# A change to a kernel

A Trainium2 kernel in raw Bass for eight cores. Each change is traced through the code before it is run; then its result is given, and at the end why.

## The inputs

From the reference program:

~~~python
D_MODEL = 1024
BATCH = 16
SEQ = 2048
DEPTH = 1
MLA_HEADS = 8
MLA_Q_RANK = 384
MLA_KV_RANK = 256
MLA_NOPE = 64
MLA_ROPE = 32
MLA_V = 64
MLA_WIDTH = MLA_HEADS * MLA_V
ROPE_THETA = 10000.0
Q_BLOCK = 128
GLA_HEADS = 4
GLA_HEAD_K = 64
GLA_HEAD_V = 128
GLA_DK = GLA_HEADS * GLA_HEAD_K
GLA_DV = GLA_HEADS * GLA_HEAD_V
GLA_GATE_RANK = 16
GLA_GATE_NORMALIZER = 16.0
GLA_CHUNK = 64
PLE_DIM = 256
EPS = 1e-6
IN_SPLITS = (
    MLA_Q_RANK,
    MLA_KV_RANK,
    MLA_ROPE,
    MLA_WIDTH,
    GLA_DK,
    GLA_DK,
    GLA_DV,
    GLA_GATE_RANK,
    GLA_DV,
    D_MODEL,
    D_MODEL,
)
IN_WIDTH = sum(IN_SPLITS)
def setup_inputs(seed: int = 0) -> dict:
    key = jax.random.key(seed)
    ks = jax.random.split(key, 24)
    f32 = jnp.float32
    def w(k, shape, fan_in):
        return jax.random.normal(k, shape, f32) * (fan_in ** -0.5)
    def gain(k, shape):
        return 1.0 + 0.02 * jax.random.normal(k, shape, f32)
    x = jax.random.normal(ks[0], (BATCH, SEQ, D_MODEL), f32)
    p = jax.random.normal(ks[1], (DEPTH, BATCH, SEQ, PLE_DIM), f32)
    offs = jax.random.randint(ks[2], (BATCH, 1), 0, 4096, dtype=jnp.int32)
    positions = offs + jnp.arange(SEQ, dtype=jnp.int32)[None, :]
    return {
        'x': x,
        'p': p,
        'positions': positions,
        'norm_in_g': gain(ks[3], (DEPTH, D_MODEL)),
        'w_in': w(ks[4], (DEPTH, D_MODEL, IN_WIDTH), D_MODEL),
        'q_norm_g': gain(ks[5], (DEPTH, MLA_Q_RANK)),
        'w_uq': w(ks[6], (DEPTH, MLA_Q_RANK, MLA_HEADS * (MLA_NOPE + MLA_ROPE)), MLA_Q_RANK),
        'kv_norm_g': gain(ks[7], (DEPTH, MLA_KV_RANK)),
        'w_ukv': w(ks[8], (DEPTH, MLA_KV_RANK, MLA_HEADS * (MLA_NOPE + MLA_V)), MLA_KV_RANK),
        'w_gk_up': w(ks[9], (DEPTH, GLA_GATE_RANK, GLA_DK), GLA_GATE_RANK),
        'b_gk': 0.1 * jax.random.normal(ks[10], (DEPTH, GLA_DK), f32),
        'gla_norm_g': gain(ks[11], (DEPTH, GLA_HEAD_V)),
        'w_mla_br': w(ks[12], (DEPTH, MLA_WIDTH, D_MODEL), MLA_WIDTH),
        'w_gla_br': w(ks[13], (DEPTH, GLA_DV, D_MODEL), GLA_DV),
        'w_out': w(ks[14], (DEPTH, D_MODEL, D_MODEL), D_MODEL),
        'w_ple': w(ks[15], (DEPTH, PLE_DIM, D_MODEL), PLE_DIM),
        'ple_norm_g': gain(ks[16], (DEPTH, D_MODEL)),
        'ple_gate_norm_g': gain(ks[17], (DEPTH, D_MODEL)),
        'w_ple_gate': w(ks[18], (DEPTH, D_MODEL, D_MODEL), D_MODEL),
        'final_norm_g': gain(ks[19], (D_MODEL,)),
    }
~~~

## The kernel

This version passes the check below. Parts that the changes do not touch are left out, as marked.

~~~python
import contextlib
import numpy as np
import concourse.bass as bass
import concourse.mybir as mybir
from concourse.bass_utils import run_bass_kernel_spmd
F32 = mybir.dt.float32
BF16 = mybir.dt.bfloat16
I32 = mybir.dt.int32
AF = mybir.ActivationFunctionType
ALU = mybir.AluOpType
NCORES = 8
SEQ = 2048
D = 1024
# ... lines 14 to 19 left out
    def mark(self, *key, by=1):
        self.total += by
        self.values[key] = self.total
        return self.sem, by
    def at(self, *key):
        return self.sem, self.known[key] if self.known is not None else 1
def _program(known):
# ... lines 27 to 30 left out
    pin = din("p", [2 * SEQ, 256])
# ... lines 32 to 54 left out
    def signal(name):
        if name not in signals:
            sem = top.enter_context(nc.semaphore("s_" + name))
            signals[name] = Signal(sem, None if known is None else known[0][name])
        return signals[name]
# ... lines 60 to 64 left out
    with top:
# ... lines 66 to 71 left out
        ident = sb(top, "ident", [128, 128], BF16)
# ... lines 73 to 75 left out
        big = top.enter_context(nc.psum_tensor("ps", [128, 8, 512], F32))
        ps = [big[:, b, :] for b in range(8)]
        tpv = ps[0].bitcast(BF16)
        kchunks = lambda w: w.rearrange("(c p) n -> p c n", p=128)
        wi = kchunks(w_in)
        SCALE = float(96 ** -0.5)
        cst_in, gc_in = signal("cst_in"), signal("gc_in")
        const_ready = signal("const_ready")
        with nc.Block() as block:
# ... lines 85 to 91 left out
            def _(dve):
                dve.wait_ge(*cst_in.at(0))
                dve.tensor_copy(out=ident[:], in_=cst[:, C_ID:C_ID + 128]).then_inc(*const_ready.mark("ident"))
                for h in range(4):
                    dve.tensor_copy(out=tri[:, h, :], in_=cst[:, C_TRI:C_TRI + 128]).then_inc(*const_ready.mark("tri", h))
                dve.wait_ge(*const_ready.at("ident"))
                dve.tensor_scalar(out=never, in0=cst[:, C_TRI:C_TRI + 128], scalar1=-1.0, scalar2=1e9,
                                  op0=ALU.add, op1=ALU.mult).then_inc(*const_ready.mark("never"))
# ... lines 100 to 111 left out
        def pass_M(wreg, g_early):
# ... lines 113 to 153 left out
            with contextlib.ExitStack() as st_:
# ... lines 155 to 163 left out
                late = h_first[:].rearrange("p c n -> p (c n)").bitcast(F32)
                xt = [sb(st_, "xt%d" % i, [128, D], F32) for i in range(2)] + [late[:, 0:D], late[:, D:2 * D]]
# ... lines 166 to 182 left out
                st = sb(st_, "stM", [128, 12], F32)
                powc = sb(st_, "powcM", [128, 2], F32)
                w_at = {n: signal("M_in_" + n) for n in ("wMa", "wMb", "wkr", "wuq", "wkk", "wkv", "gin")}
                x_in = [signal("M_x_in%d" % i) for i in range(4)]
# ... lines 187 to 193 left out
                turned, hT_full = signal("M_turned"), signal("M_hT_full")
# ... lines 195 to 222 left out
                def tensor(pe):
                    rot = [0]
                    free = {b: [] for b in range(8)}
                    def hold(b, *until):
                        for sem, v in free[b]:
                            pe.wait_ge(sem, v)
                        free[b] = list(until)
# ... lines 230 to 243 left out
                    def unit(b, u):
                        kind, c = u
                        if kind == "T":
# ... lines 247 to 249 left out
                            for k in range(8):
                                ins = pe.transpose(out=tp[:, k * 128:(k + 1) * 128], in_=hn[c][:, k * 128:(k + 1) * 128], identity=ident[:])
                                if k == 7:
                                    ins.then_inc(*turned.mark(b, c))
# ... lines 254 to 355 left out
                def sync(sp):
                    def load(b, t):
                        if b:
                            sp.wait_ge(*normed.at(b - 1, t))
                        tok = 512 * b + 128 * t
                        sp.dma_start(out=xt[t][:, :], in_=x[tok:tok + 128, :]).then_inc(*x_in[t].mark(b, t, by=16))
# ... lines 362 to 402 left out
                def gpsimd(pool):
                    def norm(b, t):
# ... lines 405 to 407 left out
                        pool.tensor_tensor(out=st[:, 4 + t:5 + t], in0=st[:, t:t + 1], in1=powc[:, 0:1], op=ALU.add).then_inc(*ms_eps.mark(b, t))
                        pool.wait_ge(*ms_eps.at(b, t))
                        pool.tensor_tensor(out=st[:, 8 + t:9 + t], in0=st[:, 4 + t:5 + t], in1=powc[:, 1:2], op=ALU.pow).then_inc(*rstd.mark(b, t))
                    def after(b, u):
                        if next_tile(b, u) is not None and b + 1 < 8:
                            norm(b + 1, next_tile(b, u))
                        elif u == ("R", 0):
# ... lines 415 to 419 left out
                            pool.tensor_tensor(out=kr[32:48, :], in0=low[32:48, 2, :], in1=low[32:48, 3, :], op=ALU.add).then_inc(*kr_rot.mark(b, 1))
                            pool.wait_ge(*kr_rot.at(b, 1))
                        elif u == ("X", 1):
# ... lines 423 to 426 left out
                            pool.tensor_tensor(out=qr[:, 1, :], in0=low[:, 2, :], in1=low[:, 3, :], op=ALU.add).then_inc(*q_rot.mark(b, 1))
                    def pair_end(b, i):
                        pool.wait_ge(*den_rc.at(b, i))
                        pool.tensor_tensor(out=dn[:], in0=dn[:], in1=sg[b % 2][:, (1 + i) % 4, :], op=ALU.mult).then_inc(*den_sg.mark(b, i))
# ... lines 431 to 434 left out
                        pool.tensor_tensor(out=ua[:, i, :], in0=oc[:], in1=dn[:], op=ALU.mult).then_inc(*ua_done.mark(b, i))
# ... lines 436 to 466 left out
                def scalar(act):
                    def stats(b, t):
                        act.wait_ge(*x_in[t].at(b, t))
                        if b:
                            act.wait_ge(*turned.at(b - 1, t))
                            act.wait_ge(*rstd.at(b - 1, t))
                        act.activation(out=hn[t][:], in_=xt[t][:, :], func=AF.Square, scale=1.0 / 32,
                                       accum_out=st[:, t:t + 1]).then_inc(*sumsq.mark(b, t))
                    def angles(b):
# ... lines 476 to 478 left out
                        act.activation(out=cs[:], in_=cs[:], func=AF.Sin, scale=TWO_PI).then_inc(*trig.mark(b))
                    def after(b, u):
# ... lines 481 to 483 left out
                        if kind in ("L", "K"):
# ... lines 485 to 490 left out
                            act.activation(out=sq[:, n, :], in_=low[:, n, :], func=AF.Square).then_inc(*low_sq.mark(b, *u))
                        elif kind == "S":
# ... lines 493 to 497 left out
                            act.activation(out=rq[:], in_=ps[bank[b, u]][:], func=AF.Ln, scale=1.0 / (256 if c else 384), bias=EPS).then_inc(*low_ln.mark(b, c))
                            act.wait_ge(*low_ln.at(b, c))
                            act.activation(out=rq[:], in_=rq[:], func=AF.Exp, scale=-0.5).then_inc(*low_rs.mark(b, c))
# ... lines 501 to 509 left out
                    def pair_end(b, i):
# ... lines 511 to 516 left out
                        act.activation(out=dn[:], in_=dn[:], func=AF.Exp, scale=-1.0).then_inc(*den_rc.mark(b, i))
                    def weights(f):
# ... lines 519 to 523 left out
                        act.activation(out=pT[f % 3][:, :, c0:512], in_=big[:, score_bank(f):score_bank(f) + 2, c0:512], func=AF.Exp,
                                       scale=SCALE).then_inc(*prob.mark(f))
# ... lines 526 to 541 left out
                def vector(dve):
                    def norm(b, t):
# ... lines 544 to 546 left out
                        dve.scalar_tensor_tensor(out=hn[t][:], in0=xt[t][:, :], scalar=st[:, 8 + t:9 + t], in1=gin_bc[:],
                                                 op0=ALU.mult, op1=ALU.mult).then_inc(*normed.mark(b, t))
                    def angles(b):
# ... lines 550 to 553 left out
                        dve.tensor_scalar(out=rev, in0=posi[:], scalar1=freq, scalar2=None, op0=ALU.mult).then_inc(*ang.mark(b, 0))
                        whole = low[:, 1:3, :].bitcast(I32)
                        dve.tensor_scalar(out=whole[:, 0, :], in0=posi[:], scalar1=freq, scalar2=0.25, op0=ALU.mult, op1=ALU.add).then_inc(*ang.mark(b, 1))
                        dve.tensor_scalar(out=whole[:, 1, :], in0=posi[:], scalar1=freq, scalar2=None, op0=ALU.mult).then_inc(*ang.mark(b, 2))
                        dve.wait_ge(*ang.at(b, 1))
                        dve.scalar_tensor_tensor(out=cs[:, 0, :], in0=rev, scalar=0.25, in1=whole[:, 0, :], op0=ALU.add, op1=ALU.subtract).then_inc(*ang.mark(b, 3))
# ... lines 560 to 562 left out
                    def after(b, u):
                        kind, c = u
                        if kind == "T":
                            tp = ps[bank[b, u]].bitcast(BF16)
                            dve.wait_ge(*turned.at(b, c))
# ... lines 568 to 580 left out
                        elif kind == "S":
                            dve.wait_ge(*low_rs.at(b, c))
                            for k in range(2 if c else 3):
                                v = ("K" if c else "L", k)
                                dve.wait_ge(*low_sq.at(b, *v))
                                dve.scalar_tensor_tensor(out=(ckvn if c else cqn)[:, k, :], in0=low[:, low_slot(v), :],
                                                         scalar=gc[:, 3 * c + k:3 * c + k + 1], in1=rq[:],
                                                         op0=ALU.mult, op1=ALU.mult).then_inc(*low_n.mark(b, c, k))
                        elif kind == "R":
# ... lines 590 to 592 left out
                            dve.tensor_tensor(out=low[0:16, 0, :], in0=p1, in1=cs[0:16, 0, :], op=ALU.mult).then_inc(*kr_mul.mark(b, 0))
                            dve.tensor_tensor(out=low[32:48, 3, :], in0=p1, in1=cs[0:16, 1, :], op=ALU.mult).then_inc(*kr_mul.mark(b, 1))
                            dve.tensor_tensor(out=low[0:16, 1, :], in0=p2, in1=cs[32:48, 1, :], op=ALU.mult).then_inc(*kr_mul.mark(b, 2))
                            dve.tensor_tensor(out=low[32:48, 2, :], in0=p2, in1=cs[32:48, 0, :], op=ALU.mult).then_inc(*kr_mul.mark(b, 3))
# ... lines 597 to 599 left out
                        elif kind == "X":
                            dve.wait_ge(*kr_rot.at(b, 1))
                            for r, n in enumerate((2, 1) if c else (0, 3)):
                                dve.tensor_tensor(out=low[:, n, :], in0=ps[bank[b, u]][:], in1=cs[:, r, :], op=ALU.mult).then_inc(*q_mul.mark(b, 2 * c + r))
                        elif kind == "V":
# ... lines 605 to 637 left out
        def pass_G(wreg, pre, hu_first, g_early):
            wP, wo, wpg, wml, wgl_, wpl = pre
# ... lines 640 to 644 left out
            with contextlib.ExitStack() as st_:
                wG = wreg[:, 0:12288].rearrange("p (c n) -> p c n", c=8)
# ... lines 647 to 664 left out
                st = [sb(st_, "stG%d" % i, [128, 3, 4], F32) for i in range(2)]
                powg = sb(st_, "powg", [128, 2, 4], F32)
                w_at = {n: signal("G_in_" + n) for n in ("wP", "wo", "wpg", "wml", "wgl_", "wpl")}
# ... lines 668 to 689 left out
                def half(h):
# ... lines 691 to 695 left out
                def tensor(pe):
                    rot = [0]
                    free = {b: [] for b in range(8)}
                    def hold(b, *until):
                        for sem, v in free[b]:
                            pe.wait_ge(sem, v)
                        free[b] = list(until)
                    def take(name, *until):
                        b = rot[0] % 3
                        rot[0] += 1
                        hold(b, *until)
# ... lines 707 to 729 left out
                    def scores(n):
# ... lines 731 to 735 left out
                        hold(3, a_out.at(n))
                        hold(4, a_out.at(n))
                        for h in range(4):
                            ins = pe.matmul(ps[3 + h % 2][:, half(h)], lhsT=kt[u % 2][lanes(h), h // 2, cols], rhs=qt[u % 2][lanes(h), h // 2, cols],
                                            start=True, stop=True)
                        ins.then_inc(*a_ps.mark(n))
                    def turn_k(n):
                        u, t = n // 4, n % 4
                        tp = ps[take(("k", n), k_tok.at(n))].bitcast(BF16)
                        for p in range(2):
                            ins = pe.transpose(out=tp[:, 128 * p:128 * p + 128], in_=kt[u % 2][:, p, 128 * t:128 * t + 128], identity=ident[:])
                        ins.then_inc(*k_turn.mark(n))
                    def outputs(n):
# ... lines 749 to 756 left out
                        hold(5, o_n.at(n))
                        hold(6, o_n.at(n))
                        for h in range(4):
                            pe.matmul(ps[5 + h % 2][:, half(h)], lhsT=AT[n % 2][:, place(h), :], rhs=vs[u % 2][:, t, 128 * h:128 * h + 128], start=True, stop=False)
                            ins = pe.matmul(ps[5 + h % 2][:, half(h)], lhsT=qt[u % 2][lanes(h), h // 2, cols], rhs=Sb[u % 2][lanes(h), h // 2, :],
                                            start=False, stop=True)
                        ins.then_inc(*o_ps.mark(n))
                    def states(n):
                        u, t = n // 4, n % 4
                        pe.wait_ge(*k_tok.at(n))
                        hold(7, s_new.at(n))
                        for h in range(4):
                            ins = pe.matmul(ps[7][lanes(h), half(h)], lhsT=ktok[n % 2][:, 64 * h:64 * h + 64],
                                            rhs=vs[u % 2][:, t, 128 * h:128 * h + 128], start=True, stop=True)
                        ins.then_inc(*s_ps.mark(n))
                    def turn_o(n):
# ... lines 773 to 775 left out
                        for h in range(4):
                            ins = pe.transpose(out=tp[:, 128 * h:128 * h + 128], in_=on[n % 2][:, place(h), :], identity=ident[:])
# ... lines 778 to 801 left out
                def sync(sp):
                    def load(u):
                        b = ORDER[u]
                        if u >= 2:
                            sp.wait_ge(*proj_ps.at(u - 2, "G", 3))
                        sp.dma_start(out=gkl[u % 2][0:16, :], in_=gl[b]).then_inc(*l_in[u % 2].mark(u, by=16))
                        sp.dma_start(out=hTs[u % 2][:], in_=hu[b, :, 0:8, :]).then_inc(*h_in[u % 2].mark(u, by=16))
# ... lines 809 to 813 left out
                    load(1)
                    for u in range(8):
                        if u + 2 < 8:
                            load(u + 2)
                        store(u)
                        if u == 1:
                            sp.wait_ge(*u_out[0].at(0))
                            sp.dma_start(out=hu_first[:], in_=hu[0]).then_inc(*hu0_in.mark(0, by=16))
                def gpsimd(pool):
# ... lines 823 to 828 left out
                    pool.dma_start(out=wpl[:], in_=kchunks(w_ple)).then_inc(*w_at["wpl"].mark(0, by=16))
# ... lines 830 to 833 left out
                    for n in range(32):
# ... lines 835 to 838 left out
                        pool.tensor_tensor(out=st[c][:, 1, :], in0=st[c][:, 0, :], in1=powg[:, 0, :], op=ALU.add).then_inc(*o_eps.mark(n))
                        pool.wait_ge(*o_eps.at(n))
                        pool.tensor_tensor(out=st[c][:, 2, :], in0=st[c][:, 1, :], in1=powg[:, 1, :], op=ALU.pow).then_inc(*o_rs.mark(n))
                def scalar(act):
                    def after(u, w):
                        kind, c = w
                        if kind == "LG":
                            if u:
                                act.wait_ge(*summed.at(u - 1, 1))
                            for p in range(2):
                                act.wait_ge(*proj_ps.at(u, "LG", p))
                                act.activation(out=soft[:, p, :], in_=ps[bank[u, "LG", p]][:], func=AF.Exp, scale=-1.0).then_inc(*e_neg.mark(u, p))
                            act.wait_ge(*e_neg.at(u, 1))
                            act.activation(out=soft[:], in_=soft[:], func=AF.Ln, bias=1.0).then_inc(*softened.mark(u))
                        elif kind == "V" and c < 3:
# ... lines 854 to 857 left out
                            if c == 2:
# ... lines 859 to 862 left out
                                act.activation(out=eb[:], in_=cum[:], func=AF.Exp, scale=-1.0 / 16).then_inc(*shrunk.mark(u))
                                act.activation(out=enb[:], in_=cum[:], func=AF.Exp, scale=1.0 / 16).then_inc(*grown.mark(u))
                        elif kind == "V":
# ... lines 866 to 869 left out
                        elif kind == "G":
# ... lines 871 to 874 left out
                    def square(n):
# ... lines 876 to 878 left out
                        act.activation(out=osq[:].rearrange("p (a h) d -> p a h d", a=2),
                                       in_=big[:, 5:7, 0:256].rearrange("p a (h d) -> p a h d", h=2), func=AF.Square, scale=float(128 ** -0.5)).then_inc(*o_sq.mark(n))
                    def state(n):
                        u, t = n // 4, n % 4
                        act.wait_ge(*s_new.at(n))
                        for p in range(2):
                            ins = act.activation(out=Sb[u % 2][:, p, :], in_=Tf[u % 2][:, p, :], func=AF.Copy, scale=el[u % 2][:, p, t + 1:t + 2])
# ... lines 886 to 900 left out
                def vector(dve):
                    def after(u, w):
                        kind, c = w
                        if kind == "V" and c == 0:
                            for p in range(2):
# ... lines 906 to 908 left out
                                dve.tensor_tensor_scan(out=cum[:, p, :], data0=Lgate[:], data1=soft[:, p, :], initial=0.0,
                                                       op0=ALU.mult, op1=ALU.add).then_inc(*summed.mark(u, p))
                        elif kind == "Q":
# ... lines 912 to 915 left out
                            dve.scalar_tensor_tensor(out=qt[u % 2][:, c, :], in0=ps[bank[u, w]][:], scalar=0.125, in1=eb[:, c, :],
                                                     op0=ALU.mult, op1=ALU.mult).then_inc(*q_out.mark(u, c))
# ... lines 918 to 926 left out
                        elif kind == "K":
# ... lines 928 to 931 left out
                            dve.tensor_tensor(out=kt[u % 2][:, c, :], in0=ps[bank[u, w]][:], in1=enb[:, c, :], op=ALU.mult).then_inc(*k_out.mark(u, c))
                    def mask(n):
# ... lines 934 to 936 left out
                        dve.tensor_tensor(out=AT[n % 2][:].rearrange("p (a h) t -> p a h t", a=2),
                                          in0=big[:, 3:5, 0:256].rearrange("p a (h t) -> p a h t", h=2),
                                          in1=tri[:].rearrange("p (a h) t -> p a h t", a=2), op=ALU.mult).then_inc(*a_out.mark(n))
# ... lines 940 to 944 left out
                    def state(n):
# ... lines 946 to 955 left out
                        for p in range(2):
                            ins = dve.scalar_tensor_tensor(out=Tf[u % 2][:, p, :], in0=Tf[u % 2][:, p, :], scalar=el[u % 2][:, p, t:t + 1],
                                                           in1=ps[7][:, 128 * p:128 * p + 128], op0=ALU.mult, op1=ALU.add)
                        ins.then_inc(*s_new.mark(n))
                    def total(n):
# ... lines 961 to 963 left out
                        dve.tensor_reduce(out=st[n % 2][:, 0, :], in_=osq[:], axis=mybir.AxisListType.X, op=ALU.add).then_inc(*o_sum.mark(n))
                    def norm(n):
# ... lines 966 to 968 left out
                        dve.tensor_tensor(out=on[n % 2][:].rearrange("p (a h) d -> p a h d", a=2),
                                          in0=big[:, 5:7, 0:256].rearrange("p a (h d) -> p a h d", h=2),
                                          in1=st[n % 2][:, 2, :].rearrange("p (a h) -> p a h", a=2).unsqueeze(3).broadcast_to([128, 2, 2, 128]), op=ALU.mult).then_inc(*o_n.mark(n))
                    def finish(n):
# ... lines 973 to 976 left out
                        dve.scalar_tensor_tensor(out=sgg[u % 2][:, :, cols], in0=ps[bank["o", n]].bitcast(BF16)[:, 0:512].rearrange("p (h t) -> p h t", h=4),
                                                 scalar=gc[:, 5:6], in1=sgg[u % 2][:, :, cols], op0=ALU.mult, op1=ALU.mult).then_inc(*ub_done.mark(n))
# ... lines 979 to 1013 left out
        def pass_P(wreg, pre, hu_first, h_first):
            wP, wo, wpg, wml, wgl_, wpl = pre
            with contextlib.ExitStack() as st_:
                gpg_bc = sb(st_, "gpg_bc", [128, D], F32)
                gple_bc = sb(st_, "gple_bc", [128, D], F32)
# ... lines 1019 to 1024 stand in the diff
                tt = [[sb(st_, "t%d%d" % (w, i), [128, 512], BF16) for i in range(2)] for w in range(2)]
                junk = sb(st_, "junkP", [128, D], BF16)
                x1n = [sb(st_, "x1n%d" % i, [128, D], BF16) for i in range(2)]
                x1nT = [sb(st_, "x1nT%d" % i, [128, 8, 128], BF16) for i in range(2)]
                pbf = [sb(st_, "pbf%d" % i, [128, 256], BF16) for i in range(2)]
                pT_ = [sb(st_, "pTP%d" % i, [128, 2, 128], BF16) for i in range(2)]
                sig = [sb(st_, "sig%d" % i, [128, D], F32) for i in range(2)]
                et = [sb(st_, "et%d" % i, [128, D], F32) for i in range(2)]
                st = sb(st_, "stP", [128, 16], F32)
# ... lines 1034 to 1041 stand in the diff
                x1_sq, x1_rs, x1_n = signal("P_x1_sq"), signal("P_x1_rs"), signal("P_x1_n")
                p_turn, pT_full, e_ps = signal("P_p_turn"), signal("P_pT_full"), signal("P_e_ps")
                e_sq, e_rs, e_n = signal("P_e_sq"), signal("P_e_rs"), signal("P_e_n")
                x1_turn, x1T_full, pg_ps = signal("P_x1_turn"), signal("P_x1T_full"), signal("P_pg_ps")
                pg_sig, e_gate, x2_done = signal("P_pg_sig"), signal("P_e_gate"), signal("P_x2_done")
                x2_sq, x2_rs, o_done = signal("P_x2_sq"), signal("P_x2_rs"), signal("P_o_done")
                powc_set, ms_eps = signal("P_powc_set"), signal("P_ms_eps")
                bank = {}
                NT = 32
# ... lines 1051 to 1056 stand in the diff
                    return 4 if n < TAIL else 2
                def r_bank(n):
                    return 6 if n == TAIL + 1 else 4
                def pg_bank(n):
                    return 4 if n == TAIL + 2 else 6
                def tensor(pe):
                    rot = [0]
                    free = {b: [] for b in range(8)}
                    def hold(b, *until):
                        for sem, v in free[b]:
                            pe.wait_ge(sem, v)
                        free[b] = list(until)
                    def take(name, *until):
                        b = 1 + rot[0] % 3
                        rot[0] += 1
                        hold(b, *until)
                        bank[name] = b
                        return b
                    def merge(g, m):
# ... lines 1076 to 1079 left out
                        for w, wy in enumerate((wml, wgl_)):
# ... lines 1081 to 1083 left out
                                                start=k == 0, stop=k == 7)
                            ins.then_inc(*mrg_ps.mark(g, m, w))
                            b = take(("y", g, m, w), prod.at(g, m, w))
                            for c in range(4):
# ... lines 1088 to 1097 stand in the diff
                        cs = slice(t * 128, (t + 1) * 128)
                        b = r_bank(n)
                        hold(b, x1_done.at(n))
                        hold(b + 1, x1_done.at(n))
                        if t == 0:
                            pe.wait_ge(*merged.at(g, 7))
                        for half in range(2):
                            for m in range(8):
                                ins = pe.matmul(ps[b + half][:], lhsT=mgs[g % 2][:, m, cs], rhs=wo[:, m, half * 512:(half + 1) * 512],
                                                start=m == 0, stop=m == 7)
                        ins.then_inc(*out_ps.mark(n))
                    def turn_x1(n):
                        pe.wait_ge(*x1_n.at(n))
                        hold(0, x1T_full.at(n))
                        for c in range(8):
                            ins = pe.transpose(out=tpv[:, c * 128:(c + 1) * 128], in_=x1n[n % 2][:, c * 128:(c + 1) * 128], identity=ident[:])
                        ins.then_inc(*x1_turn.mark(n))
                    def embed(n):
                        b = e_bank(n)
                        pe.wait_ge(*pT_full.at(n))
# ... lines 1118 to 1124 stand in the diff
                        pe.wait_ge(*x1T_full.at(n))
                        for half in range(2):
                            hold(pg_bank(n) + half, pg_sig.at(n))
                            for c in range(8):
                                ins = pe.matmul(ps[pg_bank(n) + half][:], lhsT=x1nT[n % 2][:, c, :], rhs=wpg[:, c, half * 512:(half + 1) * 512],
# ... lines 1130 to 1134 left out
                    for n in range(NT - 4):
                        g, t = n // 4, n % 4
                        turn_p(n)
                        residual(n)
                        merge(g + 1, 2 * t)
                        turn_x1(n)
# ... lines 1141 to 1162 stand in the diff
                        sp.dma_start(out=hus[g % 2][:, :, :], in_=hu[g]).then_inc(*hu_in[g % 2].mark(g, by=16))
                    last(sp, "G_ub_done", "G_u_out0", "G_u_out1")
                    load_hu(1)
                    for n, dst, src in (("gpg", gpg_bc, g_pg), ("gple", gple_bc, g_ple), ("gfin", gfin_bc, g_fin)):
                        sp.dma_start(out=dst[:], in_=src.partition_broadcast(128)).then_inc(*g_at[n].mark(0, by=16))
# ... lines 1168 to 1185 stand in the diff
                            pool.wait_ge(*out_ps.at(4 * (g - 2) + 3))
                        pool.tensor_tensor(out=mgs[g % 2][:, m, :], in0=tt[0][m % 2][:], in1=tt[1][m % 2][:], op=ALU.add).then_inc(*merged.mark(g, m))
                    def x1_rsqrt(n):
                        pool.wait_ge(*x1_sq.at(n))
                        if n >= 2:
                            pool.wait_ge(*pg_sig.at(n - 2))
                        if n:
                            pool.wait_ge(*x1_rs.at(n - 1))
                        pool.tensor_tensor(out=st[:, 2:3], in0=st[:, 0:1], in1=powc[:, 0:1], op=ALU.add).then_inc(*ms_eps.mark(0, n))
                        pool.wait_ge(*ms_eps.at(0, n))
                        pool.tensor_tensor(out=x1_root(n), in0=st[:, 2:3], in1=powc[:, 1:2], op=ALU.pow).then_inc(*x1_rs.mark(n))
                    def rsqrt(col, squared, used, done, n):
                        pool.wait_ge(*squared.at(n))
                        if n:
                            pool.wait_ge(*used.at(n - 1))
                            pool.wait_ge(*done.at(n - 1))
                        pool.tensor_tensor(out=st[:, col + 2:col + 3], in0=st[:, col:col + 1], in1=powc[:, 0:1], op=ALU.add).then_inc(*ms_eps.mark(col, n))
                        pool.wait_ge(*ms_eps.at(col, n))
                        pool.tensor_tensor(out=st[:, col + 1:col + 2], in0=st[:, col + 2:col + 3], in1=powc[:, 1:2], op=ALU.pow).then_inc(*done.mark(n))
                    last(pool, "G_ub_done", "G_u_out0", "G_u_out1")
                    load_p(0)
                    load_p(1)
# ... lines 1208 to 1212 left out
                    for n in range(TAIL):
                        g, t = n // 4, n % 4
                        if n:
                            rsqrt(8, x2_sq, o_done, x2_rs, n - 1)
                        x1_rsqrt(n)
# ... lines 1218 to 1236 stand in the diff
                    def own_junk(sig_, *key):
                        for sem, v in last_junk:
                            act.wait_ge(sem, v)
                        last_junk[:] = [sig_.at(*key)]
# ... lines 1241 to 1245 left out
                                act.wait_ge(*prod.at(*prev, w))
                            act.activation(out=sa[w][m % 2][:], in_=ps[bank["mrg", g, m, w]][:], func=AF.Sigmoid).then_inc(*gated.mark(g, m, w))
                    def x1_stats(n):
                        act.wait_ge(*x1_done.at(n))
# ... lines 1250 to 1256 stand in the diff
                        if n:
                            act.wait_ge(*e_rs.at(n - 1))
                        act.activation(out=junk[:], in_=bank_pair(e_bank(n)), func=AF.Square, scale=1.0 / 32, accum_out=st[:, 4:5]).then_inc(*e_sq.mark(n))
                    def turn_x1(n):
                        act.wait_ge(*x1_turn.at(n))
                        if n >= 2:
                            act.wait_ge(*pg_ps.at(n - 2))
                        act.copy(out=x1nT[n % 2][:], in_=tpv.rearrange("p (c t) -> p c t", c=8)).then_inc(*x1T_full.mark(n))
                    def ple_gate(n):
# ... lines 1266 to 1268 left out
                        act.wait_ge(*x1_rs.at(n))
                        act.activation(out=sig[n % 2][:], in_=bank_pair(pg_bank(n)), func=AF.Sigmoid, scale=x1_root(n)).then_inc(*pg_sig.mark(n))
                    def x2_stats(n):
                        act.wait_ge(*x2_done.at(n))
# ... lines 1273 to 1279 stand in the diff
                    for n in range(TAIL):
                        g, t = n // 4, n % 4
                        if n:
                            ple_gate(n - 1)
# ... lines 1284 to 1286 left out
                        turn_x1(n)
                        e_stats(n)
                        gates(g + 1, 2 * t + 1)
                    ple_gate(TAIL - 1)
                    x2_stats(TAIL - 1)
# ... lines 1292 to 1299 stand in the diff
                            x1_stats(n + 2)
                        ple_gate(n)
                    x2_stats(NT - 1)
                    drain(act, "P")
                def vector(dve):
                    def products(g, m):
                        for w in range(2):
                            dve.wait_ge(*y_ps.at(g, m, w))
                            dve.wait_ge(*gated.at(g, m, w))
                            prev = (g, m - 2) if m >= 2 else (g - 1, m + 6)
                            if prev[0] >= 0:
                                dve.wait_ge(*merged.at(*prev))
                            dve.tensor_tensor(out=tt[w][m % 2][:], in0=ps[bank["y", g, m, w]][:], in1=sa[w][m % 2][:],
# ... lines 1313 to 1332 stand in the diff
                        elif n >= 2:
                            dve.wait_ge(*x2_done.at(n - 2))
                        dve.wait_ge(*e_rs.at(n))
                        dve.scalar_tensor_tensor(out=et[n % 2][:], in0=bank_pair(e_bank(n)), scalar=st[:, 5:6], in1=gple_bc[:],
                                                 op0=ALU.mult, op1=ALU.mult).then_inc(*e_n.mark(n))
                    def gate_embed(n):
                        dve.wait_ge(*pg_sig.at(n))
                        dve.wait_ge(*e_n.at(n))
                        dve.tensor_tensor(out=et[n % 2][:], in0=et[n % 2][:], in1=sig[n % 2][:], op=ALU.mult).then_inc(*e_gate.mark(n))
# ... lines 1342 to 1353 stand in the diff
                        products(0, m)
                    for n in range(NT - 4):
                        g, t = n // 4, n % 4
                        evac_p(n)
                        if n:
                            gate_embed(n - 1)
                        residual(n)
                        x1_norm(n)
                        if n:
                            final(n - 1)
                        products(g + 1, 2 * t)
                        embed(n)
                        products(g + 1, 2 * t + 1)
                    evac_p(TAIL)
# ... lines 1368 to 1385 stand in the diff
                return tensor, sync, gpsimd, scalar, vector
        with contextlib.ExitStack() as wr_:
            wreg = sb(wr_, "wreg", [128, 14208], BF16)
            g_early = (sb(wr_, "wg17", [32, 256], BF16), sb(wr_, "gkl0", [32, 512], BF16), sb(wr_, "hTG0", [128, 8, 512], BF16))
            mla = pass_M(wreg, g_early)
            with contextlib.ExitStack() as wp_:
                pre = tuple(sb(wp_, n, sh, BF16) for n, sh in (
                    ("wP", [128, 8, 2048]), ("wo", [128, 8, D]), ("wpg", [128, 8, D]), ("wml", [128, 4, D]), ("wglb", [128, 4, D]), ("wpl", [128, 2, D])))
                hu_first = sb(wp_, "hu0", [128, 16, 512], BF16)
                gla = pass_G(wreg, pre, hu_first, g_early)
                out_ = pass_P(wreg, pre, hu_first, g_early[2])
# ... lines 1397 to 1475 left out
~~~

## The check

Each version is built for the chip and then run in the instruction-level simulator with its race detector on. The run must end, and the outputs must be finite and agree with the reference within bounds. A version can fail by a data race, a semaphore race, a deadlock, NaN or inf, wrong values, a read of memory that it has not written, or a refusal by the build. The simulator fills memory that was never written with NaN and refuses most reads of bytes that still belong to an earlier tile.

## Change 1, to the kernel above

~~~diff
--- before.py
+++ after.py
@@ -1019,6 +1019,9 @@
                 gfin_bc = sb(st_, "gfin_bc", [128, D], F32)
                 NX = 4
                 xt = [sb(st_, "xtP%d" % i, [128, D], F32) for i in range(NX)]
+                xt_last = [hu_first[:, 4 * i:4 * i + 4, :].rearrange("p c n -> p (c n)").bitcast(F32) for i in range(NX)]
+                p_last = [wreg[:, 12288 + 256 * i:12544 + 256 * i] for i in range(2)]
+                pT_last = [wreg[:, 12800 + 256 * i:13056 + 256 * i].rearrange("p (c n) -> p c n", c=2) for i in range(2)]
                 hus = [hu_first, wreg[:, 0:8192].rearrange("p (c n) -> p c n", c=16)]
                 mgs = [wreg[:, 8192:12288].rearrange("p (c n) -> p c n", c=8), h_first]
                 sa = [[sb(st_, "sa%d%d" % (w, i), [128, 512], BF16) for i in range(2)] for w in range(2)]
@@ -1034,8 +1037,8 @@
                 powc = sb(st_, "powc", [128, 2], F32)
                 g_at = {n: signal("P_in_" + n) for n in ("gpg", "gple", "gfin")}
                 hu_in = [signal("P_hu_in%d" % i) for i in range(2)]
-                x_in = [signal("P_x_in%d" % i) for i in range(NX)]
-                p_in = [signal("P_p_in%d" % i) for i in range(2)]
+                x_in = [signal("P_x_in%d" % i) for i in range(2 * NX)]
+                p_in = [signal("P_p_in%d" % i) for i in range(4)]
                 o_out = [signal("P_o_out%d" % i) for i in range(NX)]
                 mrg_ps, y_ps, gated, prod, merged = signal("P_mrg_ps"), signal("P_y_ps"), signal("P_gated"), signal("P_prod"), signal("P_merged")
                 out_ps, x1_done = signal("P_out_ps"), signal("P_x1_done")
@@ -1051,6 +1054,20 @@
                 def bank_pair(b):
                     return big[:, b:b + 2, :].rearrange("p a n -> p (a n)")
                 TAIL = NT - 4
+                def x_tile(n):
+                    return xt[n % NX][:] if n < TAIL else xt_last[n - TAIL]
+                def p_tile(n):
+                    return pbf[n % 2][:] if n < NT - 2 else p_last[n - NT + 2]
+                def p_turned(n):
+                    return pT_[n % 2][:] if n < NT - 2 else pT_last[n - NT + 2]
+                def x_at(n):
+                    return x_in[n % NX if n < TAIL else NX + n - TAIL]
+                def p_at(n):
+                    return p_in[n % 2 if n < NT - 2 else n - NT + 4]
+                def p_bank(n):
+                    return 0 if n < TAIL else 1
+                def turned(n):
+                    return ps[p_bank(n)].bitcast(BF16)
                 def x1_root(n):
                     return st[:, 12 + n % 2:13 + n % 2]
                 def e_bank(n):
@@ -1088,10 +1105,10 @@
                                 ins = pe.matmul(ps[b][:], lhsT=wy[:, c, ms], rhs=hu_[:, 8 + 4 * w + c, :], start=c == 0, stop=c == 3)
                             ins.then_inc(*y_ps.mark(g, m, w))
                     def turn_p(n):
-                        pe.wait_ge(*p_in[n % 2].at(n))
-                        hold(0, pT_full.at(n))
+                        pe.wait_ge(*p_at(n).at(n))
+                        hold(p_bank(n), pT_full.at(n))
                         for c in range(2):
-                            ins = pe.transpose(out=tpv[:, c * 128:(c + 1) * 128], in_=pbf[n % 2][:, c * 128:(c + 1) * 128], identity=ident[:])
+                            ins = pe.transpose(out=turned(n)[:, c * 128:(c + 1) * 128], in_=p_tile(n)[:, c * 128:(c + 1) * 128], identity=ident[:])
                         ins.then_inc(*p_turn.mark(n))
                     def residual(n):
                         g, t = n // 4, n % 4
@@ -1118,7 +1135,7 @@
                         for half in range(2):
                             hold(b + half, e_sq.at(n), e_n.at(n))
                             for c in range(2):
-                                ins = pe.matmul(ps[b + half][:], lhsT=pT_[n % 2][:, c, :], rhs=wpl[:, c, half * 512:(half + 1) * 512],
+                                ins = pe.matmul(ps[b + half][:], lhsT=p_turned(n)[:, c, :], rhs=wpl[:, c, half * 512:(half + 1) * 512],
                                                 start=c == 0, stop=c == 1)
                         ins.then_inc(*e_ps.mark(n))
                     def ple_gate(n):
@@ -1141,22 +1158,26 @@
                         embed(n)
                         merge(g + 1, 2 * t + 1)
                         ple_gate(n)
-                    for n in (TAIL, TAIL + 1):
-                        turn_p(n)
-                        residual(n)
+                    turn_p(TAIL)
+                    residual(TAIL)
+                    turn_p(TAIL + 1)
+                    residual(TAIL + 1)
+                    turn_p(TAIL + 2)
+                    turn_p(TAIL + 3)
                     for n in range(TAIL, NT):
                         embed(n)
                         turn_x1(n)
                         if n + 2 < NT:
-                            turn_p(n + 2)
                             residual(n + 2)
                         ple_gate(n)
                     drain(pe, "P")
                 def sync(sp):
                     def load(n):
-                        if n >= NX:
+                        if n == TAIL:
+                            sp.wait_ge(*y_ps.at(6, 7, 1))
+                        elif NX <= n < TAIL:
                             sp.wait_ge(*o_out[n % NX].at(n - NX))
-                        sp.dma_start(out=xt[n % NX][:], in_=x[128 * n:128 * n + 128, :]).then_inc(*x_in[n % NX].mark(n, by=16))
+                        sp.dma_start(out=x_tile(n), in_=x[128 * n:128 * n + 128, :]).then_inc(*x_at(n).mark(n, by=16))
                     def load_hu(g):
                         if g >= 2:
                             sp.wait_ge(*y_ps.at(g - 2, 7, 1))
@@ -1168,18 +1189,21 @@
                     for n in range(2):
                         load(n)
                     for n in range(NT):
-                        if n + 2 < NT:
+                        if n + 2 < TAIL:
                             load(n + 2)
+                        elif n + 2 == TAIL:
+                            for late in range(TAIL, NT):
+                                load(late)
                         if n % 4 == 0 and n // 4 + 2 < 8:
                             load_hu(n // 4 + 2)
                         sp.wait_ge(*o_done.at(n))
-                        sp.dma_start(out=out[128 * n:128 * n + 128, :], in_=xt[n % NX][:]).then_inc(*o_out[n % NX].mark(n, by=16))
+                        sp.dma_start(out=out[128 * n:128 * n + 128, :], in_=x_tile(n)).then_inc(*o_out[n % NX].mark(n, by=16))
                     drain(sp, "P")
                 def gpsimd(pool):
                     def load_p(n):
-                        if n >= 2:
+                        if 2 <= n < NT - 2:
                             pool.wait_ge(*p_turn.at(n - 2))
-                        pool.dma_start(out=pbf[n % 2][:], in_=pin[128 * n:128 * n + 128, :]).then_inc(*p_in[n % 2].mark(n, by=16))
+                        pool.dma_start(out=p_tile(n), in_=pin[128 * n:128 * n + 128, :]).then_inc(*p_at(n).mark(n, by=16))
                     def join(g, m):
                         pool.wait_ge(*prod.at(g, m, 1))
                         if g >= 2 and m == 0:
@@ -1218,19 +1242,22 @@
                         join(g + 1, 2 * t)
                         rsqrt(4, e_sq, e_n, e_rs, n)
                         load_p(n + 2)
+                        if n >= TAIL - 2:
+                            load_p(n + 4)
                         join(g + 1, 2 * t + 1)
                     rsqrt(8, x2_sq, o_done, x2_rs, TAIL - 1)
                     x1_rsqrt(TAIL)
-                    load_p(TAIL + 2)
-                    for n in range(TAIL, NT):
-                        if n + 1 < NT:
-                            x1_rsqrt(n + 1)
-                        rsqrt(4, e_sq, e_n, e_rs, n)
-                        if n > TAIL:
-                            rsqrt(8, x2_sq, o_done, x2_rs, n - 1)
-                        elif n == TAIL:
-                            load_p(TAIL + 3)
-                    rsqrt(8, x2_sq, o_done, x2_rs, NT - 1)
+                    x1_rsqrt(TAIL + 1)
+                    rsqrt(4, e_sq, e_n, e_rs, TAIL)
+                    x1_rsqrt(TAIL + 2)
+                    rsqrt(4, e_sq, e_n, e_rs, TAIL + 1)
+                    rsqrt(8, x2_sq, o_done, x2_rs, TAIL)
+                    x1_rsqrt(TAIL + 3)
+                    rsqrt(4, e_sq, e_n, e_rs, TAIL + 2)
+                    rsqrt(8, x2_sq, o_done, x2_rs, TAIL + 1)
+                    rsqrt(4, e_sq, e_n, e_rs, TAIL + 3)
+                    rsqrt(8, x2_sq, o_done, x2_rs, TAIL + 2)
+                    rsqrt(8, x2_sq, o_done, x2_rs, TAIL + 3)
                     drain(pool, "P")
                 def scalar(act):
                     last_junk = []
@@ -1250,7 +1277,7 @@
                         own_junk(x1_sq, n)
                         if n:
                             act.wait_ge(*x1_rs.at(n - 1))
-                        act.activation(out=junk[:], in_=xt[n % NX][:], func=AF.Square, scale=1.0 / 32, accum_out=st[:, 0:1]).then_inc(*x1_sq.mark(n))
+                        act.activation(out=junk[:], in_=x_tile(n), func=AF.Square, scale=1.0 / 32, accum_out=st[:, 0:1]).then_inc(*x1_sq.mark(n))
                     def e_stats(n):
                         act.wait_ge(*e_ps.at(n))
                         own_junk(e_sq, n)
@@ -1273,7 +1300,7 @@
                         own_junk(x2_sq, n)
                         if n:
                             act.wait_ge(*x2_rs.at(n - 1))
-                        act.activation(out=junk[:], in_=xt[n % NX][:], func=AF.Square, scale=1.0 / 32, accum_out=st[:, 8:9]).then_inc(*x2_sq.mark(n))
+                        act.activation(out=junk[:], in_=x_tile(n), func=AF.Square, scale=1.0 / 32, accum_out=st[:, 8:9]).then_inc(*x2_sq.mark(n))
                     last(act, "G_ub_done", "G_u_out0", "G_u_out1")
                     for m in range(8):
                         gates(0, m)
@@ -1292,8 +1319,8 @@
                     x1_stats(TAIL)
                     x1_stats(TAIL + 1)
                     for n in range(TAIL, NT):
+                        turn_x1(n)
                         e_stats(n)
-                        turn_x1(n)
                         if n > TAIL:
                             x2_stats(n - 1)
                         if n + 2 < NT:
@@ -1313,20 +1340,20 @@
                                               op=ALU.mult).then_inc(*prod.mark(g, m, w))
                     def evac_p(n):
                         dve.wait_ge(*p_turn.at(n))
-                        if n >= 2:
+                        if 2 <= n < NT - 2:
                             dve.wait_ge(*e_ps.at(n - 2))
-                        dve.tensor_copy(out=pT_[n % 2][:], in_=tpv[:, 0:256].rearrange("p (c t) -> p c t", c=2)).then_inc(*pT_full.mark(n))
+                        dve.tensor_copy(out=p_turned(n), in_=turned(n)[:, 0:256].rearrange("p (c t) -> p c t", c=2)).then_inc(*pT_full.mark(n))
                     def residual(n):
                         dve.wait_ge(*out_ps.at(n))
-                        dve.wait_ge(*x_in[n % NX].at(n))
-                        dve.tensor_tensor(out=xt[n % NX][:], in0=xt[n % NX][:], in1=bank_pair(r_bank(n)), op=ALU.add).then_inc(*x1_done.mark(n))
+                        dve.wait_ge(*x_at(n).at(n))
+                        dve.tensor_tensor(out=x_tile(n), in0=x_tile(n), in1=bank_pair(r_bank(n)), op=ALU.add).then_inc(*x1_done.mark(n))
                     def x1_norm(n):
                         if n == 0:
                             dve.wait_ge(*g_at["gpg"].at(0))
                         elif n >= 2:
                             dve.wait_ge(*x1_turn.at(n - 2))
                         dve.wait_ge(*x1_done.at(n))
-                        dve.tensor_tensor(out=x1n[n % 2][:], in0=xt[n % NX][:], in1=gpg_bc[:], op=ALU.mult).then_inc(*x1_n.mark(n))
+                        dve.tensor_tensor(out=x1n[n % 2][:], in0=x_tile(n), in1=gpg_bc[:], op=ALU.mult).then_inc(*x1_n.mark(n))
                     def embed(n):
                         if n == 0:
                             dve.wait_ge(*g_at["gple"].at(0))
@@ -1342,12 +1369,12 @@
                         dve.wait_ge(*e_gate.at(n))
                         dve.wait_ge(*x1_n.at(n))
                         dve.wait_ge(*x1_sq.at(n))
-                        dve.tensor_tensor(out=xt[n % NX][:], in0=xt[n % NX][:], in1=et[n % 2][:], op=ALU.add).then_inc(*x2_done.mark(n))
+                        dve.tensor_tensor(out=x_tile(n), in0=x_tile(n), in1=et[n % 2][:], op=ALU.add).then_inc(*x2_done.mark(n))
                     def final(n):
                         if n == 0:
                             dve.wait_ge(*g_at["gfin"].at(0))
                         dve.wait_ge(*x2_rs.at(n))
-                        dve.scalar_tensor_tensor(out=xt[n % NX][:], in0=xt[n % NX][:], scalar=st[:, 9:10], in1=gfin_bc[:],
+                        dve.scalar_tensor_tensor(out=x_tile(n), in0=x_tile(n), scalar=st[:, 9:10], in1=gfin_bc[:],
                                                  op0=ALU.mult, op1=ALU.mult).then_inc(*o_done.mark(n))
                     last(dve, "G_ub_done", "G_u_out0", "G_u_out1")
                     for m in range(8):
@@ -1368,18 +1395,19 @@
                     gate_embed(TAIL - 1)
                     residual(TAIL)
                     x1_norm(TAIL)
-                    final(TAIL - 1)
                     evac_p(TAIL + 1)
                     residual(TAIL + 1)
                     x1_norm(TAIL + 1)
+                    evac_p(TAIL + 2)
+                    evac_p(TAIL + 3)
+                    final(TAIL - 1)
                     for n in range(TAIL, NT):
                         embed(n)
+                        if n + 2 < NT:
+                            residual(n + 2)
+                            x1_norm(n + 2)
                         if n > TAIL:
                             final(n - 1)
-                        if n + 2 < NT:
-                            evac_p(n + 2)
-                            residual(n + 2)
-                            x1_norm(n + 2)
                         gate_embed(n)
                     final(NT - 1)
                     drain(dve, "P")
~~~

### Trace

1. The diff in order.
- New tiles: `xt_last` (four views of `hu_first`), `p_last` and `pT_last` (views of `wreg` columns 12288 to 13312).
- `x_in` grows from 4 to 8 semaphores, `p_in` from 2 to 4.
- Helpers choose tile, semaphore and bank: `x_tile`, `p_tile`, `p_turned`, `x_at`, `p_at`, `p_bank`, `turned`.
- PE: `turn_p` uses bank 1 for n ≥ 28; `embed` reads `p_turned(n)`; in the tail, turn_p(30) and turn_p(31) move ahead of the loop.
- SP: loads 28..31 are issued together at n = 26, behind `y_ps.at(6, 7, 1)`.
- Pool: load_p(30) and load_p(31) move to n = 26 and 27; the tail order is unrolled.
- ACT: `turn_x1` goes before `e_stats` in the tail.
- DVE: evac_p(30) and evac_p(31) come early, and `final` moves later.

2. Shapes. `hu_first` is [128, 16, 512] BF16. Four rows are 2048 BF16, which is 4096 bytes or 1024 F32, equal to D; i = 3 ends at row 16. Merging adjacent rows and then bitcasting is the form already used for `late`. `p_last` covers 12288:12544 and 12544:12800, `pT_last` 12800:13056 and 13056:13312. All lie inside 14208 and clear of `mgs[0]`, which ends at 12288. No SBUF is added. Indices: `x_in` 4 + (28..31) − 28 = 4..7; `p_in` for 30 and 31 is 2 and 3. `turned` in pass_M is a local of another function.

3. Does a load into `xt_last` overwrite hu data still needed? `hus[0]` holds even g, so the last is g = 6 (load_hu(6) at n = 16; load_hu(7), at n = 20, goes to `wreg`). PE reads g = 6 in merge(6, ·) during n = 20..23. The last read is the y matmul of (6, 7, 1), after the gate matmuls on the same queue, and the Trainium skill's TensorE page says matmuls complete in program order. `sp.wait_ge(*y_ps.at(6, 7, 1))` precedes load(28), and 29..31 follow on the same sequencer after that wait. Nothing later loads `hu_first`. The first user, DVE residual, waits `x_at(n)`. Ordered.

4. Can `p_last` or `pT_last` collide with earlier users of `wreg`? The visible G view `wG` ends at 12288. Pool waits `last(pool, "G_ub_done", "G_u_out0", "G_u_out1")` before its P work, and DVE has the matching wait; the last G outputs follow PE's earlier reads. `hus[1]` ends at 8192. The G lines that might name 12288 onward are left out, but the same waits stand after them.

5. p path. In the loop Pool issues load_p(2..29). At n = 26 it issues 28 then 30, at n = 27 it issues 29 then 31. Loads 28 and 29 wait p_turn(26) and p_turn(27) for `pbf`. Loads 30 and 31 own fresh tiles and semaphores, so waiving the wait exposes nothing. turn_p waits `p_at(n)`. evac_p(28) and evac_p(29) keep the waits e_ps(26) and e_ps(27); 30 and 31 write `pT_last`, each once. `embed` waits pT_full(n). Every byte is written before its first read.

6. Bank 1. Merges rotate over banks 1 to 3 through `take`, and their consumers sit in `free`. After merge(7, 7), turn_p(28) runs `hold(1, ...)`, which waits for the last gated or prod reader there. turn_p(29) waits pT_full(28), 30 waits pT_full(29), 31 waits pT_full(30). Tail embeds use 2 and 3, residuals 4/5 (6/7 for 29), gates 6/7 (4/5 for 30). Bank 0 is left to turn_x1, whose hold at 28 is x1T_full(27). `evac_p` waits p_turn(n) and then reads the same `turned(n)` that PE wrote, so with these holds bank 1 has no collision.

7. Does the new order deadlock at the tail entry?
- PE: turn_p(28), residual(28) (needs e_sq(27), e_n(27)), turn_p(29), residual(29) (needs pg_sig(27)), turn_p(30), turn_p(31).
- DVE: evac_p(28), gate_embed(27), residual(28), x1_norm(28), evac_p(29), residual(29), x1_norm(29), evac_p(30), evac_p(31), final(27).
- turn_p(31) needs load 31, which Pool issues at n = 27, and pT_full(30), which DVE reaches before final(27). ACT's ple_gate(27) and x2_stats(27) need nothing from final(27). Pool's rsqrt8(27) needs x2_sq(27) and o_done(26). x1_stats(29) needs x1_rs(28), Pool's next item. This part runs through.

8. Trip n = 28. PE: embed(28), turn_x1(28), residual(30) after x1_done(28), gate(28) after x1_done(29). ACT: turn_x1(28), e_stats(28), x1_stats(30), ple_gate(28). Pool: x1_rsqrt(29), rsqrt4(28), then x1_rsqrt(30), which blocks on pg_sig(28). Does ACT need anything behind that block? x1_stats(30) needs x1_done(30) and x1_rs(29). DVE's embed(28) needs e_rs(28), ahead of the block; residual(30) and x1_norm(30) follow. ple_gate(28) then releases Pool, and gate_embed(28) gives x2_done(28).

9. Trip n = 29. ACT: turn_x1(29), e_stats(29), x2_stats(28), x1_stats(31), ple_gate(29). Pool gives e_rs(29), so DVE runs embed(29), residual(31), x1_norm(31), then final(28). That needs x2_rs(28): x2_sq(28) is in, and o_done(27) came from final(27). Pool's x1_rsqrt(31) waits x1_sq(31) and pg_sig(29); PE's gate(29) needs pg_sig(28). None of these needs final(28) first.

10. Trips 30 and 31. rsqrt4(30) gives embed(30); rsqrt8(29), with o_done(28), gives final(29). gate(30) on bank 4 waits x1_done(31), already in. rsqrt4(31) needs e_n(30). rsqrt8(30) needs x2_sq(30), from ACT at n = 31, and gives final(30) after embed(31). rsqrt8(31) waits o_done(30). Pool lists each of x1 28..31, e 28..31 and x2 27..31 once, in increasing order, so the tick values agree.

11. Reuse under the new orders. `x1n` is kept by x1_turn(n − 2), `x1nT` by pg_ps(n − 2), `et` by x2_done(n − 2), the `st` roots by pg_sig(n − 2), e_n(n − 1) and o_done(n − 1). `junk` passes through `own_junk`, built in ACT's new order; turn_x1 does not touch it.

12. Removed wait: load(28) no longer waits o_out[0].at(24), so store(24) and store(28) may both be in flight on `o_out[0]`. The DMA page warns that two such DMAs can satisfy an intermediate count early. Does any wait ask for one? The last is load(24)'s 6 × 16 = 96, taken before store(24) is issued on the same queue; loads 28..31 ask for none. Only the closing drain remains, its body left out; a wait for the total of 128 needs every increment. The dropped wait protected `xt`, which tail loads no longer write.

13. Operand rules. The xt_last tiles are F32 SBUF views starting at multiples of 4096 bytes in the tensor. The bank 1 transposes are unit-step 128-column BF16 runs, like those of bank 0. Six more semaphores join P's 42; the whole total cannot be formed.

14. Weighing. The riskiest new access is the load of x into `hu_first`, closed by `sp.wait_ge(*y_ps.at(6, 7, 1))`. The next is the pairs of stores sharing an `o_out` semaphore (24 and 28, and likewise 25 to 27 with 29 to 31), which no intermediate wait reads. The orders were followed to the last trip without a cycle. The forecast is a pass, with slight doubt over the unseen drain.

Verdict before the run: it passes the check (chance of passing: 88 in 100).

### Result

The version passed the check.

## Why change 1 passed

A near version failed with a semaphore race:

~~~text
SemaphoreRace: PE (I-9890) waits for semaphore $208 s_P_p_in0 >= 240, which can be met by Pool (I-11975) (incremented it to 240) and also by Pool (I-11976) (incremented it to 256): on hardware the wait may pass after either.
~~~

From that version to this one (the hunks that bear on the fault; 3 others are left out):

~~~diff
--- before.py
+++ after.py
@@ -1038,6 +1038,6 @@
                 g_at = {n: signal("P_in_" + n) for n in ("gpg", "gple", "gfin")}
                 hu_in = [signal("P_hu_in%d" % i) for i in range(2)]
-                x_in = [signal("P_x_in%d" % i) for i in range(NX)]
-                p_in = [signal("P_p_in%d" % i) for i in range(2)]
+                x_in = [signal("P_x_in%d" % i) for i in range(2 * NX)]
+                p_in = [signal("P_p_in%d" % i) for i in range(4)]
                 o_out = [signal("P_o_out%d" % i) for i in range(NX)]
                 mrg_ps, y_ps, gated, prod, merged = signal("P_mrg_ps"), signal("P_y_ps"), signal("P_gated"), signal("P_prod"), signal("P_merged")
@@ -1061,4 +1061,8 @@
                 def p_turned(n):
                     return pT_[n % 2][:] if n < NT - 2 else pT_last[n - NT + 2]
+                def x_at(n):
+                    return x_in[n % NX if n < TAIL else NX + n - TAIL]
+                def p_at(n):
+                    return p_in[n % 2 if n < NT - 2 else n - NT + 4]
                 def p_bank(n):
                     return 0 if n < TAIL else 1
@@ -1102,5 +1106,5 @@
                             ins.then_inc(*y_ps.mark(g, m, w))
                     def turn_p(n):
-                        pe.wait_ge(*p_in[n % 2].at(n))
+                        pe.wait_ge(*p_at(n).at(n))
                         hold(p_bank(n), pT_full.at(n))
                         for c in range(2):
@@ -1197,5 +1204,5 @@
                         if 2 <= n < NT - 2:
                             pool.wait_ge(*p_turn.at(n - 2))
-                        pool.dma_start(out=p_tile(n), in_=pin[128 * n:128 * n + 128, :]).then_inc(*p_in[n % 2].mark(n, by=16))
+                        pool.dma_start(out=p_tile(n), in_=pin[128 * n:128 * n + 128, :]).then_inc(*p_at(n).mark(n, by=16))
                     def join(g, m):
                         pool.wait_ge(*prod.at(g, m, 1))
~~~

The easiest place to break was the p prefetch. In the last two loop trips Pool issues `load_p(n + 2)` and then `load_p(n + 4)`, so load 30 follows load 28 directly. `if 2 <= n < NT - 2` exempts loads 30 and 31 from the `p_turn` wait. In the kernel before the change, load 30 waited for `p_turn.at(28)`, so PE had already passed its wait for load 28.

The near version kept `p_in[n % 2]`. Loads 0, 2, ..., 28 are fifteen, or 240, and load 30 makes 256. Those are the message's numbers: I-11975 is then likely load 28, I-11976 load 30 and PE I-9890 the wait in `turn_p(28)`. The message says that either increment can meet the wait; nothing in the near version held load 30's increment behind that wait or behind load 28's increments. The Trainium skill's DMA page gives the hardware reason: increments of two DMAs in flight on one semaphore can fill a count before the earlier data has landed.

Here `p_in[n % 2 if n < NT - 2 else n - NT + 4]` gives loads 30 and 31 semaphores 2 and 3, and `pe.wait_ge(*p_at(n).at(n))` uses the same mapping. Separate tiles alone were not enough. The batched x loads likewise get `x_in` 4 to 7; no message shows a race there. The chip itself was not run.

The trace in hindsight. Step 5 decided it: loads 30 and 31 own "fresh tiles and semaphores", so dropping their wait is safe; the near run shows the semaphores matter as much as the tiles. Its reason was brief and did not count 240 against 256. Step 4 rested partly on left-out G lines and step 12 on the unseen drain. The pass settles both for the simulator, as it does the tail order of steps 7 to 10.

To carry over. When a prefetch is moved ahead of the wait that kept it behind the consumer of the previous load, check that it has its own tile and either its own completion semaphore or increments ordered after those that the earlier wait counts, and that producer and waiter choose the semaphore by the same index.
